# A change to a kernel

A Trainium2 kernel in raw Bass. Each change is traced through the code before it is run; then its result is given, and at the end why.

## The inputs

From the reference program:

~~~python
D_MODEL = 1024
BATCH = 1
SEQ = 2048
DEPTH = 1
D_MIX = D_MODEL
D_A = D_MIX // 4
D_B = D_MIX // 4
D_C = D_MIX // 2
A_HEADS = 4
A_HEAD_DIM = D_A // A_HEADS
SGU_CHUNK = 128
CONV_WIDTH = 31
C_HEADS = 4
C_HEAD_DIM = D_C // C_HEADS
HGRN_CHUNK = 64
LN_EPS = 1e-5
DEEPNORM_ALPHA = (2 * DEPTH) ** 0.25
DEEPNORM_BETA = (8 * DEPTH) ** -0.25
SPLIT_SIZES = (D_A, D_A, D_A, D_B, D_B, D_B, D_C, D_C, D_C, D_C)
D_IN = 3 * D_A + 3 * D_B + 4 * D_C
_first_inputs = first_inputs
_narrow_inputs = first_inputs
D_MIX_2 = D_MODEL
POOL_WINDOWS = (2, 4, 8, 16)
N_POOL_GROUPS = len(POOL_WINDOWS)
POOL_WIDTH = D_MIX_2 // 4
POOL_GROUP = POOL_WIDTH // N_POOL_GROUPS
DIFF_WIDTH = D_MIX_2 // 2
DIFF_HEAD_DIM = 64
DIFF_HEADS = DIFF_WIDTH // (2 * DIFF_HEAD_DIM)
SB_WIDTH = D_MIX_2 - POOL_WIDTH - DIFF_WIDTH
SB_HEAD_DIM = 64
SB_HEADS = SB_WIDTH // SB_HEAD_DIM
D_IN_2 = POOL_WIDTH + 3 * DIFF_WIDTH + 3 * SB_WIDTH
D_FF = -(-(8 * D_MODEL) // (3 * 256)) * 256
Q_BLOCK = 128
def setup_inputs(seed=0):
    out = dict(first_inputs(seed))
    for name, value in second_inputs(seed + 1).items():
        if name != "x":
            out[name + "_2"] = value
    return out
def setup_inputs(seed=0):
    import zlib
    import numpy as np
    out = dict(_drawn_inputs(seed))
    spreads = {}
    factors = {'lam_q2_2': 64.0, 'lam_k2_2': 64.0}
    for name, (base, spread) in spreads.items():
        noise = np.random.default_rng([zlib.crc32(name.encode()), seed]).standard_normal(out[name].shape)
        drawn = base * np.exp(spread * noise) if base else spread * noise
        out[name] = __import__('jax').numpy.asarray(drawn.astype(out[name].dtype))
    for name, factor in factors.items():
        out[name] = (out[name] * factor).astype(out[name].dtype)
    return out
~~~

## The kernel

This version passes the check below. Parts that the changes do not touch are left out, as marked.

~~~python
from contextlib import ExitStack
import concourse.bass as bass
from concourse import mybir
import numpy as np
ACT = mybir.ActivationFunctionType
ALU = mybir.AluOpType
AX = mybir.AxisListType
F32 = mybir.dt.float32
F32R = mybir.dt.float32r
BF16 = mybir.dt.bfloat16
I32 = mybir.dt.int32
S, D, T, F = 2048, 1024, 1024, 2816
# ... lines 13 to 31 left out
class Done:
    __slots__ = ("q", "fn", "waits", "used", "val", "dma")
    @property
    def sem(self):
        return self.dma[0] if self.dma else self.q.sem
    def value(self):
        return self.dma[1] if self.dma else self.val
def flat(waits):
    for w in waits:
        if w is None:
            continue
        if isinstance(w, (list, tuple)):
            yield from flat(w)
        else:
            yield w
class Queue:
    def __init__(self, sem):
        self.sem, self.ops = sem, []
    def __call__(self, fn, *waits):
        o = Done()
        o.q, o.fn, o.waits, o.used, o.val, o.dma = self, fn, list(flat(waits)), False, 0, None
        for w in o.waits:
# ... lines 54 to 56 left out
    def last(self):
        for o in reversed(self.ops):
            if not o.dma:
                return o
        return None
# ... lines 62 to 67 left out
    def emit(self, e):
        seen = {}
        for o in self.ops:
            need = {}
            for w in o.waits:
                k = id(w.sem)
                if k not in need or need[k][1] < w.value():
                    need[k] = (w.sem, w.value())
            for k, (sem, v) in need.items():
                if seen.get(k, 0) < v:
                    e.wait_ge(sem, v)
# ... lines 79 to 82 left out
            if o.dma:
                ins.then_inc(o.dma[0], 16)
            elif o.used:
                ins.then_inc(self.sem, 1)
class Slot:
    def __init__(self, ap=None, sem=None):
        self.ap, self.free, self.sem, self.n = ap, [], sem, 0
def take(slot):
    while slot.free is None:
        yield "blocked"
    w, slot.free = slot.free, None
    return w
def grab(slot):
    assert slot.free is not None
    w, slot.free = slot.free, None
    return w
def build(nc, xt, xr, w1, wo1, w2, wo2, wgu, wd, rep, par, sgu_t, lam, masks, rows, out):
    ctx = ExitStack()
    sem = lambda name: ctx.enter_context(nc.semaphore(name))
    sb = lambda name, shape, off, dt=F32: nc.alloc_sbuf_tensor_at(name, [128] + shape, dt, offset=off)
    PE, ACTQ, DVE, POOL, SP = (Queue(sem(n)) for n in ("s_pe", "s_act", "s_dve", "s_pool", "s_sp"))
    C0 = 1152
    off = C0
    R0 = C0 + 10752
# ... lines 107 to 131 left out
    SS = const("ss", [16])
    NB = const("nb", [12, 2, 2])
# ... lines 134 to 136 left out
    US = const("us", [2, 16])
# ... lines 138 to 140 left out
    RING = 3
    RH = sb("ring_hi", [RING, 1024], R0, F32R)
    RL = sb("ring_lo", [RING, 1024], R0 + 12288, F32R)
    RAW = sb("ring_raw", [3, 1024], R0 + 24576)
    A0 = R0 + 36864
    B0 = A0 + 65536
    W0 = B0 + 65536
    AH = sb("a_hi", [8, 1024], A0, F32R)
    AL = sb("a_lo", [8, 1024], A0 + 32768, F32R)
    BH = sb("b_hi", [8, 1024], B0, F32R)
    BL = sb("b_lo", [8, 1024], B0 + 32768, F32R)
# ... lines 152 to 158 left out
    SCT = sb("sct", [8, 128], B0)
    KT = sb("kt", [8, 128], B0 + 4096)
    TB = sb("tb", [1024], B0 + 32768)
    SBUF = sb("sstate", [8, 128], B0 + 32768 + 4096)
    HC = [sb(f"hc{i}", [1054], B0 + 20480 + 4224 * i) for i in range(2)]
    CT = sb("ct", [8, 256], B0 + 32768 + 20480)
    CS = sb("cs", [512], B0 + 32768 + 28672)
    CY = sb("cy", [512], B0 + 32768 + 30720)
    ACC = [sb(f"acc{i}", [1024], B0 + 8192 + 4096 * i) for i in range(2)]
    BG = [sb(f"bg{i}", [1024], B0 + 32768 + 8192 + 4096 * i) for i in range(2)]
    XR = sb("xres", [8, 1024], W0)
    HT1 = [sb(f"htmp{i}", [1024], o) for i, o in enumerate((W0 + 32768, A0, A0 + 32768))]
    REP = [sb(f"rep{i}", [1024], W0 + 36864 + 4096 * i) for i in range(3)]
    SH = [sb(f"sh{i}", [1024], A0 + 8192 + 8192 * i, F32R) for i in range(3)]
    SL = [sb(f"sl{i}", [1024], A0 + 12288 + 8192 * i, F32R) for i in range(3)]
    VST = sb("vst", [2, 8, 128], A0 + 40960)
    PX = [sb(f"px{i}", [1039], A0 + 49152 + 4160 * i) for i in range(3)]
    UB = (W0, B0)
    UK = [sb(f"uk{i}", [2, 2048], UB[i], F32R) for i in range(2)]
    UV = [sb(f"uv{i}", [16, 128], UB[i] + 16384) for i in range(2)]
    UQ = [sb(f"uq{i}", [2, 2, 512], (W0 + 24576, R0)[i], F32R) for i in range(2)]
    ROWB_B = [sb(f"rowb{i}", [2048], (B0 + 57344, W0 + 32768, W0 + 40960)[i]) for i in range(3)]
    ROWA_B = [sb(f"rowa{i}", [2048], B0 + 24576 + 8192 * i) for i in range(4)]
    ROWA_A = [sb(f"rowc{i}", [1024], B0 + 24576 + 4096 * i) for i in range(RA)]
    ROWB_A = [sb(f"rowd{i}", [1024], W0 + 32768 + 4096 * i) for i in range(4)]
    ORAW = [sb(f"oraw{i}", [8, 128], R0 + 8192 + 4096 * i) for i in range(2)]
    ATS = [sb(f"ats{i}", [512], R0 + 16384 + 2048 * i) for i in range(4)]
    wo_at = [[W0, W0 + 8192, B0 + 49152, W0 + 24576, W0 + 16384, B0 + 40960, B0 + 24576, B0 + 32768],
             [W0, W0 + 8192, W0 + 24576, W0 + 16384] + [B0 + 24576 + 8192 * i for i in range(4)]]
    WO = [[(sb(f"wo_h{hf}{k}", [1024], o, F32R), sb(f"wo_l{hf}{k}", [1024], o + 4096, F32R))
           for k, o in enumerate(at)] for hf, at in enumerate(wo_at)]
# ... lines 190 to 204 stand in the diff
    ONES = sb("ones", [128], W0 + 8192)
    RW = sb("rw", [512], W0 + 9216)
    LJ = sb("lj", [64], W0 + 12288)
    SM = sb("sm", [32], W0 + 13312)
    PSALL = ctx.enter_context(nc.psum_tensor("ps", [128, 4096], F32))
    PS = [PSALL[:, 512 * i:512 * i + 512] for i in range(8)]
    BK = [Slot(PS[i]) for i in range(8)]
    x1s = nc.dram_tensor("x1_scr", [16, 128, 1024], F32, kind="Internal").ap()
    ksc = nc.dram_tensor("k_scr", [6, 2, 128, 2048], F32, kind="Internal").ap()
    qsc = nc.dram_tensor("q_scr", [6, 2, 128, 1024], F32, kind="Internal").ap()
    vsc = nc.dram_tensor("v_scr", [6, 128, 16, 128], F32, kind="Internal").ap()
    dsems = {}
    def dma(q, key, dst, src, *waits):
        if key not in dsems:
            dsems[key] = [sem("d_" + key), 0, None]
        d = dsems[key]
        o = q(lambda e: e.dma_start(dst, src), d[2], *waits)
        d[1] += 16
        o.dma = (d[0], d[1])
        d[2] = o
        return o
    def engines():
        return [q.last() for q in (PE, ACTQ, DVE, POOL) if q.last()]
    def fence():
        return [q.last() for q in (PE, ACTQ, DVE, POOL) if q.last()] + [d[2] for d in dsems.values()]
    f32 = lambda ap: ap.bitcast(F32)
    act = lambda o, i, func, *w, **kw: ACTQ(lambda e: e.activation(o, i, func, **kw), *w)
    copy = lambda o, i, *w, **kw: act(o, i, ACT.Copy, *w, **kw)
    tt = lambda q, o, a, b, op, *w: q(lambda e: e.tensor_tensor(o, a, b, op=op), *w)
    ts = lambda q, o, a, s1, s2, op0, op1, *w: (
        q(lambda e: e.tensor_scalar(o, a, s1, s2, op0=op0, op1=op1), *w) if op1 is not None
# ... lines 236 to 238 left out
    mm = lambda o, l, r, start, stop, *w: PE(lambda e: e.matmul(o, l, r, start=start, stop=stop), *w)
    tr = lambda o, i, *w: PE(lambda e: e.transpose(o, i, IDF[0:i.shape[0], 0:i.shape[0]]), *w)
    def split(src, hi, lo, he, le, *waits):
        if he == "pool":
            a = ts(POOL, hi, src, 1.0, 0.0, ALU.mult, ALU.add, *waits)
        elif he == "act":
            a = copy(hi, src, *waits)
        else:
            a = ts(DVE, hi, src, 1.0, 0.0, ALU.mult, ALU.add, *waits)
        b = tt(POOL if le == "pool" else DVE, lo, src, f32(hi), ALU.subtract, a, *waits)
        return [a, b]
    def products(o, pairs, *waits, begin=True, end=True):
        n = len(pairs)
        for i, (ah, al, bh, bl, w) in enumerate(pairs):
            mm(o, ah, bh, begin and i == 0, False, w, *(waits if i == 0 else ()))
            mm(o, ah, bl, False, False)
            t = mm(o, al, bh, False, end and i == n - 1)
        return t
    def rsqrt(o, a, mul, eps, *waits):
        n = a.shape[1]
# ... lines 259 to 285 stand in the diff
            j["slot"], (hi, lo), waits = s, s.ap, grab(s)
            ptr["ring"] += 1
        else:
            g = j["gate"]() if j["gate"] else []
# ... lines 290 to 308 stand in the diff
            if not split_next():
                yield "blocked"
# ... lines 311 to 325 stand in the diff
            for p in range(parts):
# ... lines 327 to 334 stand in the diff
        nb = 0
        for name in ORDER2:
            for p in range(2 if name[1] == "v" else 1):
                job(f"w2{hf}{name}{p}", w2[nb])
                nb += 1
# ... lines 340 to 350 stand in the diff
    POOL(lambda e: e.memset(PH[:, :, :], 0.0))
    t_init = POOL(lambda e: e.memset(STATE[:, :, :], 0.0))
    gates["x0"] = []
    for _ in range(11):
        split_next()
    t_par = dma(ACTQ, "par", PT[:, :], par)
    t_sgu = dma(ACTQ, "sgu", WT[:, :, :], sgu_t.rearrange("p (h t) -> p h t", h=4))
    t_msk = dma(ACTQ, "msk", TMPC[:, :], masks)
    t_lam = dma(ACTQ, "lam", LAMT[:, :, :], lam.rearrange("p (h t) -> p h t", h=4))
    t_row = dma(ACTQ, "row", ROWT[0:1, :], rows)
    pre = {}
    def late():
        for _ in range(12):
            yield
        t_wt = POOL(lambda e: e.affine_select(WT[:, :, :], WT[:, :, :], [[0, 4], [1, 128]], ALU.is_ge, 0.0,
                                              base=0, channel_multiplier=-1), t_sgu)
# ... lines 367 to 371 left out
        t = tt(DVE, sg[0], pc("hg_lb"), pc("hg_lb"), ALU.subtract, t_par)
        t = act(sg[1], sg[0], ACT.Exp, t)
        t = DVE(lambda e: e.reciprocal(sg[2], sg[1]), t)
        t = tt(DVE, sg[3], sg[1], sg[2], ALU.mult, t)
        t = tt(DVE, LB[:, :], sg[3], sg[3], ALU.subtract, t)
        t_lb = ts(DVE, OML[:, :], LB[:, :], -1.0, 1.0, ALU.mult, ALU.add, t)
        a = stt(LJ[:, :], LAMT[:, 0, :], 1.0, LAMT[:, 1, :], ALU.mult, ALU.mult, t_lam, accum_out=SM[:, 24:25])
        b = stt(LJ[:, :], LAMT[:, 2, :], 1.0, LAMT[:, 3, :], ALU.mult, ALU.mult, a, accum_out=SM[:, 25:26])
        t = act(SM[:, 26:28], SM[:, 24:26], ACT.Exp, a, b)
        t = tt(DVE, SM[:, 28:29], SM[:, 26:27], SM[:, 27:28], ALU.subtract, t)
        t_nlam = ts(DVE, NLAM[:, :], SM[:, 28:29], 0.2, -1.0, ALU.add, ALU.mult, t)
        for _ in range(4):
# ... lines 384 to 394 left out
        BK[7].free, BK[6].free = [t], [t_b2]
        pre.update(idb=t_idb, mc=t_mc, ms=t_ms, dg=t_dg, lb=t_lb, nlam=t_nlam, b2=t_b2, wt=t_wt)
        pre["all"] = engines()
        yield
    def run(*threads):
        live = [[g, w] for g, w in threads]
        idle = 0
        while live:
# ... lines 403 to 414 left out
            assert idle < 40, "threads wait for each other"
    def first(hf, wbuf, wfree, ydone):
# ... lines 417 to 426 left out
        outs = [dsems[f"out{t}"][2] for t in (6, 7)] + [POOL.last()] if hf else []
        gts = Slot()
        gts.free = list(wfree) + outs
# ... lines 430 to 435 left out
        def feature(*names):
            for c in range(2):
                cs = slice(512 * c, 512 * c + 512)
                for name in names:
                    blk = yield from get(f"w1{hf}{name}0", 2 if name == names[-1] else 0)
                    wh, wl = blk["hl"]
# ... lines 442 to 458 left out
        def pair(name, dst, func, w0):
            b0 = yield from get(f"w1{hf}{name}0")
            b1 = yield from get(f"w1{hf}{name}1", 1)
            toks = []
            for tp in range(4):
                b, w = yield from bank()
                for s in range(2):
                    ti = 2 * tp + s
                    tc_ = slice(128 * ti, 128 * ti + 128)
# ... lines 468 to 487 left out
        def evac1(name, c, b, t):
            cs = slice(512 * c, 512 * c + 512)
# ... lines 490 to 541 left out
        def until(key, n=2):
            while len(ev.get(key, [])) < n:
                yield "blocked"
        def hgrn():
# ... lines 546 to 551 left out
            for h in range(4):
# ... lines 553 to 559 left out
                rdy = [t_k] + ev[f"q{h}"]
# ... lines 561 to 680 left out
                for g in range(2):
# ... lines 682 to 686 left out
                    cs = slice(512 * g, 512 * g + 512)
# ... lines 688 to 697 left out
                for g in range(2):
                    cs = slice(512 * g, 512 * g + 512)
# ... lines 700 to 716 left out
        def conv():
            hs, last, taps = [None, None], [None, None], [0, 0]
# ... lines 719 to 763 left out
            for i in range(2):
                for c in range(2):
# ... lines 766 to 770 left out
                    cs = slice(512 * c, 512 * c + 512)
# ... lines 772 to 777 left out
        def sgu():
# ... lines 779 to 791 left out
            for g in range(2):
                cs = slice(512 * g, 512 * g + 512)
# ... lines 794 to 936 left out
        at = dict(tile=0, a=0, b=0, turn=0)
# ... lines 938 to 972 left out
    def second(hf, hT, started, env):
# ... lines 974 to 976 left out
        vst, px, ns = Slot(), Slot(), [0]
# ... lines 978 to 989 left out
        def feature(names):
            at = {}
            for c in range(2):
                cs = slice(512 * c, 512 * c + 512)
                for name in names:
                    blk = yield from get(f"w2{hf}{name}0")
                    wh, wl = blk["hl"]
# ... lines 997 to 1018 left out
                    hi = copy(sh[:, cs], PS[b][:, :], t, ev[name, "w"])
                    lo = tt(DVE, sl[:, cs], PS[b][:, :], f32(sh[:, cs]), ALU.subtract, hi, ev[name, "w"])
# ... lines 1021 to 1033 left out
        def pair(name):
            b0 = yield from get(f"w2{hf}{name}0")
            b1 = yield from get(f"w2{hf}{name}1", 1)
            vw = yield from take(vst)
            es = []
            for tp in range(4):
                h = yield from hw((2 * tp, 2 * tp + 1))
                b, w = yield from bank()
                for s in range(2):
                    ti = 2 * tp + s
                    tc_ = slice(128 * ti, 128 * ti + 128)
# ... lines 1045 to 1076 left out
        def until(key, n=2):
            while len(ev.get(key, [])) < n:
                yield "blocked"
        def pool():
            for j in range(2):
# ... lines 1082 to 1085 left out
                rdy = [h] + ev[f"u{j}"]
                ph = ts(POOL, PH[:, j, :], e[:, 1024:1039], 1.0, 0.0, ALU.mult, ALU.add, rdy)
                t2 = tt(DVE, a[:, 0:1038], e[:, 0:1038], e[:, 1:1039], ALU.add, rdy, pw)
                if j == 0:
                    t4 = tt(DVE, b[64:128, 0:1036], a[64:128, 0:1036], a[64:128, 2:1038], ALU.add, t2, pw)
                    o0, o1, w0, w1_ = 14, 12, 2, 4
                    td = [t2, t4]
                else:
                    t4 = tt(DVE, b[:, 0:1036], a[:, 0:1036], a[:, 2:1038], ALU.add, t2, pw)
# ... lines 1095 to 1098 left out
                parts = []
# ... lines 1100 to 1113 left out
                for c in range(2):
# ... lines 1115 to 1118 left out
                    cs = slice(512 * c, 512 * c + 512)
# ... lines 1120 to 1128 left out
    def attention(hf, env):
# ... lines 1130 to 1133 left out
        loaded, qloaded = {}, {}
# ... lines 1135 to 1166 left out
        ROWA, ROWB = (ROWA_A, ROWB_A) if hf == 0 else (ROWA_B, ROWB_B)
        NA, NR = len(ROWA), len(ROWB)
# ... lines 1169 to 1180 left out
        def qk(st, r, b):
# ... lines 1182 to 1189 left out
            for c in range(0, wd_, 512):
                ww = min(512, wd_ - c)
                o = PSALL[:, 512 * j + c:512 * j + c + ww]
                ks = slice(1024 * b + c, 1024 * b + c + ww)
# ... lines 1194 to 1209 left out
        def score_units(st, fd):
            n, x = st["n"], st["x"]
            nblk = -(-n // 8)
            ra, rb = ROWA[x % NA], ROWB[x % NR]
# ... lines 1214 to 1225 left out
            def unit(r, b):
                t, src, sl, bk = qk(st, r, b)
                row, rf = ((ra, rowa[x % NA]), (rb, rowb[x % NR]))[r]
                e = DVE(lambda e_: e_.tensor_scalar(row[:, sl], src, -0.125, None, op0=ALU.mult, op1=ALU.min,
                                                    accum_out=NB[:, p, r, b:b + 1]), t, rf, fd, used.get(x - 12))
# ... lines 1231 to 1246 left out
        def combine(st, fd):
            x, L = st["x"], 128 * st["n"]
            ra, rb = ROWA[x % NA][:, 0:L], ROWB[x % NR][:, 0:L]
# ... lines 1250 to 1258 left out
        def stick(st):
            x, L = st["x"], 128 * st["n"]
            ra, rb = ROWA[x % NA], ROWB[x % NR]
# ... lines 1262 to 1292 left out
        def valued(fd):
            st, g, m, e, si = waiting.pop(0)
# ... lines 1295 to 1309 left out
            c1 = copy(ORAW[u % 2][:, i, vz], PS[b][:, vz], p, st["rl"], used.get(("oraw", u % 2, i // 4)), fd, scale=rl)
# ... lines 1311 to 1320 left out
        def value_units(st, fd):
            def unit(g):
                transposed(st, g, fd)
                while len(waiting) > 2:
                    valued(fd)
            return [lambda g=g: unit(g) for g in range(-(-st["n"] // 4))]
        def norm(st, g, fd):
# ... lines 1328 to 1334 left out
            c2 = act(ATS[si][:, :], ORAW[x][:, ts_, :].rearrange("p n v -> p (n v)"), ACT.Square,
                     used["ss", u, g], used.get(("ats", si)), fd)
            c3 = DVE(lambda e: e.tensor_reduce(US[:, x, ms], ATS[si][:, :].rearrange("p (n b) -> p n b", b=w),
# ... lines 1338 to 1344 left out
            def flip():
# ... lines 1346 to 1349 left out
                cs = slice(512 * g, 512 * g + 512)
                h_ = copy(AH[:, st["mt"], cs], PS[b][:, :], t, env["dense2d"], scale=g_)
# ... lines 1352 to 1357 left out
        def attend():
# ... lines 1359 to 1361 left out
            for s in ring:
                fd += yield from take(s)
            kbuf[1].free = list(env["dense2"])
            vbuf[1].free = list(env["dense2"])
            uqs[1].free = list(fd)
            N = len(steps)
            for x in range(N + LV):
                now[0] = x
                st = steps[x] if x < N else None
                mid = steps[x - 1] if 0 < x <= N else None
                old = steps[x - LV] if x >= LV else None
                if st:
                    while (st["u"], "k") not in loaded or (st["u"], st["i"] // 4) not in qloaded:
                        yield "blocked"
                A = score_units(st, fd) if st else []
                B = value_units(old, fd) if old else []
                order = [((k + 0.0) / len(A), 0, f) for k, f in enumerate(A)]
                order += [((k + 0.5) / len(B), 1, f) for k, f in enumerate(B)]
                if mid and mid["kind"] == "d":
                    order.append((-0.1, 2, lambda: exps(mid, 1, fd)))
                    order.append((0.3, 2, lambda: exps(mid, 0, fd)))
                    order.append((0.8, 2, lambda: combine(mid, fd)))
                elif mid:
                    order.append((-0.1, 2, lambda: stick(mid)))
                for _, _, f in sorted(order, key=lambda o: o[:2]):
                    f()
                    yield
                while tail and tail[0][0] <= x:
                    tail.pop(0)[1]()
                    yield
                while settle and settle[0][0] <= x:
                    _, k, v = settle.pop(0)
# ... lines 1394 to 1400 stand in the diff
                yield
                while settle:
                    _, k, v = settle.pop(0)
                    env["mix"][k] = v
                if len(tail) > 1:
                    tail.pop(0)[1]()
            env["attn"] = engines()
            for _ in range(8):
                yield
                while settle:
                    _, k, v = settle.pop(0)
                    env["mix"][k] = v
            for _, f in tail:
                f()
            for _, k, v in settle:
                env["mix"][k] = v
            for s in ring:
                s.free = engines()
# ... lines 1419 to 1487 stand in the diff
                bl.append(j)
            for t in range(8):
                tc_ = slice(128 * t, 128 * t + 128)
                for n in range(2):
# ... lines 1492 to 1502 stand in the diff
                    xacc[t][n] = [e]
                    BK[b].free = [e]
                if g == 10:
                    norm(t)
                    if t % 2:
                        last(t - 1)
                    if hf == 0 and t > 0 and ptr["split"] < where["w11glu10"]:
                        split_next()
                    if t and t % 2 == 0:
                        last(t - 1)
                if t % 2:
# ... lines 1514 to 1525 stand in the diff
            x = XR2[t][:, :]
            if t % 2:
                a = copy(x, x, fin[t], xacc[t], scale=RS[:, t:t + 1])
                a = tt(POOL, x, x, FG[:, :], ALU.mult, a, fin["fg"])
# ... lines 1530 to 1543 stand in the diff
        env = {"mix": {}}
        if hf == 0:
            wall = [j["done"] for j in jobs[:10]]
        else:
            wall = [q.last() for q in (PE, ACTQ, DVE)] + [dsems[f"out{t}"][2] for t in range(6)]
        ths = first(hf, wbuf, wall, ydone)
        class Ready:
            def __init__(self, d):
                self.d = d
            def __getitem__(self, k):
                return self.d[k]
        full = lambda d: all((k, c) in d for k in range(8) for c in range(2))
        def start1():
            if "sgu" not in ydone or "conv" not in ydone or not full(ydone):
                return None
            if "start1" not in env:
                env["start1"] = engines()
            return env["start1"]
        def start2():
            return env.get("attn")
# ... lines 1564 to 1567 left out
        def a1(p):
            env["a1"] = p
        def b1():
            env["o1"] = engines() + [spill[hf, t] for t in range(8)]
        after_hgrn = lambda: ydone["hgrn"] + wall if "hgrn" in ydone else None
        after_keys = lambda: env.get("qk")
        loads1 = [(t, after_hgrn) for t in range(4)] + [(-1, after_hgrn)] + [(t, start1) for t in (-2, -3, 4, 5, 6, 7)]
        loads2 = [(t, after_keys) for t in range(4)] + [(t, start2) for t in (-1, 4, 5, 6, 7)]
        p1 = project(hf, 1, BH, BL, ydone, begin1, start1, loads1, hT1, xd1, a1, b1)
        th2 = second(hf, hT1, lambda: "a1" in env, env)
        th3 = attention(hf, env)
        fth, a2, b2 = ffn(hf, hT2, xd2, env)
        p2 = project(hf, 2, AH, AL, env["mix"], begin2, start2, loads2, hT2, xd2, a2, b2)
        run(*([(late(), 1)] if hf == 0 else []), *ths, (p1, 1), *th2, *th3, (p2, 1), *fth)
        wbuf = env["w_end"]
    SP(None, [d[2] for d in dsems.values()])
# ... lines 1584 to 1602 left out
def layout(i):
# ... lines 1604 to 1612 left out
    gu = np.stack([f(i["w_gate_2"])[0], f(i["w_up_2"])[0]]).reshape(2, 8, 128, 22, 128)
# ... lines 1614 to 1668 left out
~~~

## The check

Each version is built for the chip and then run in the instruction-level simulator with its race detector on. The run must end, and the outputs must be finite and agree with the reference within bounds. A version can fail by a data race, a semaphore race, a deadlock, NaN or inf, wrong values, a read of memory that it has not written, or a refusal by the build. The simulator fills memory that was never written with NaN and refuses most reads of bytes that still belong to an earlier tile.

## Change 1, to the kernel above

~~~diff
--- before.py
+++ after.py
@@ -190,15 +190,20 @@
     XR2 = [sb(f"xres2{t}", [1024], B0 + 4096 * t + (32768 if t > 5 else 0)) for t in range(8)]
     HT2 = [sb(f"ht2{i}", [1024], W0 + 32768 + 4096 * i) for i in range(3)]
     REP2 = sb("rep2x", [1024], W0 + 45056)
-    AFH = sb("af_hi", [4, 1024], B0 + 24576, F32R)
-    AFL = sb("af_lo", [4, 1024], B0 + 40960, F32R)
-    WD = [(sb(f"wd_hi{i}", [1024], W0 + 8192 * i, F32R), sb(f"wd_lo{i}", [1024], W0 + 8192 * i + 4096, F32R))
-          for i in range(4)]
-    SIL = [sb(f"sil{i}", [512], W0 + 32768 + 2048 * i) for i in range(2)]
-    AT = [sb(f"at{i}", [512], W0 + 36864 + 2048 * i) for i in range(2)]
+    AFH = sb("af_hi", [2, 1024], B0 + 24576, F32R)
+    AFL = sb("af_lo", [2, 1024], B0 + 32768, F32R)
+    WD = [(sb(f"wd_hi{i}", [1024], B0 + 40960 + 8192 * i, F32R), sb(f"wd_lo{i}", [1024], B0 + 45056 + 8192 * i, F32R))
+          for i in range(2)]
+    TF = [(sb(f"tf_hi{i}", [4, 512], W0 + 16384 * i, F32R), sb(f"tf_lo{i}", [4, 512], W0 + 16384 * i + 8192, F32R))
+          for i in range(3)]
+    RHF, RLF = ([sb(f"{n}{i}", [1024], R0 + o + 4096 * i) for i in range(RING)] for n, o in (("rhf", 0), ("rlf", 12288)))
+    AHP, ALP = sb("a_hi_p", [8, 1024], A0), sb("a_lo_p", [8, 1024], A0 + 32768)
+    AFHP, AFLP = sb("af_hi_p", [2, 1024], B0 + 24576), sb("af_lo_p", [2, 1024], B0 + 32768)
+    TFP = [(sb(f"tf_hi_p{i}", [4, 512], W0 + 16384 * i), sb(f"tf_lo_p{i}", [4, 512], W0 + 16384 * i + 8192))
+           for i in range(3)]
     JUNK = sb("junk", [1024], W0 + 40960)
     FG = sb("fg", [1024], W0 + 45056)
-    XRAW = [sb(f"xraw{i}", [1024], B0 + 32768 + 4096 * i) for i in range(8)]
+    XRAW = [[sb(f"xraw{hf}{i}", [1024], (B0 + 32768, W0)[hf] + 4096 * i) for i in range(8)] for hf in range(2)]
     TMPC = sb("tmpc", [256], W0)
     LAMT = sb("lamt", [4, 64], W0 + 1024)
     ROWT = sb("rowt", [768], W0 + 2048)
@@ -259,27 +264,49 @@
         t = ts(POOL, o, a, mul, eps, ALU.mult, ALU.add, *waits)
         return tt(POOL, o, o, MHALF[:, 0:1].to_broadcast([128, n]), ALU.pow, t)
     jobs, where = [], {}
-    def job(name, src, dst=None, gate=None, eng=("pool", "pool"), raw=None):
+    def job(name, src, dst=None, gate=None, eng=("pool", "pool"), raw=None, wide=False, pair=0):
         where[name] = len(jobs)
-        jobs.append(dict(src=src, dst=dst, gate=gate, eng=eng, done=None, slot=None, raw=raw, own=raw is not None))
+        jobs.append(dict(src=src, dst=dst, gate=gate, eng=eng, done=None, slot=None, raw=raw, wide=wide, pair=pair,
+                         forms=[]))
     raw = [Slot(RAW[:, i, :]) for i in range(3)]
+    for i, r in enumerate(raw):
+        r.sem = f"raw{i}"
     ring = [Slot((RH[:, i, :], RL[:, i, :])) for i in range(RING)]
-    ptr = {"load": 0, "split": 0, "ring": 0, "raw": 0}
+    ptr = {"load": 0, "split": 0, "ring": 0}
+    wide = {"forms": None}
     def load_next():
         j = jobs[ptr["load"]]
         r, key = j["raw"], f"res{ptr['load'] % 8}"
+        if r is not None and r.free is None:
+            return False
         if r is None:
-            r, key = raw[ptr["raw"] % 3], f"raw{ptr['raw'] % 3}"
+            if wide["forms"] and not j["wide"] and wide["raw"] in raw:
+                raw.remove(wide["raw"])
+            r = raw[0]
             if r.free is None:
                 return False
-            ptr["raw"] += 1
+            key = r.sem
+            raw.append(raw.pop(0))
         j["raw"], j["loaded"] = r, dma(SP, key, r.ap, j["src"], grab(r))
         ptr["load"] += 1
         return True
+    half = []
     def split_next():
+        while half:
+            half.pop(0)()
+        while ptr["load"] < len(jobs) and load_next():
+            pass
+        if ptr["split"] == len(jobs):
+            return False
         n = ptr["split"]
         j = jobs[n]
+        if j["pair"]:
+            return combine_next(n, j)
+        if ptr["load"] <= n:
+            return False
         if j["dst"] is None:
+            if wide["forms"] and not narrow():
+                return False
             s = ring[ptr["ring"] % RING]
             if s.free is None:
                 return False
@@ -290,19 +317,93 @@
             if g is None:
                 return False
             (hi, lo), waits = j["dst"], g
-        while ptr["load"] <= n:
-            assert load_next()
-        he, le = j["eng"]
+        he, le = j["eng"][:2]
         src = j["raw"].ap
         if len(hi.shape) == 3:
             src = src.rearrange("p (a b) -> p a b", a=hi.shape[1])
+        j["hl"] = (hi, lo)
+        ptr["split"] += 1
+        if "later" in j["eng"]:
+            h_ = copy(hi, src, j["loaded"], waits)
+            def lower():
+                j["done"] = [h_, tt(POOL if le == "pool" else DVE, lo, src, f32(hi), ALU.subtract, h_, j["loaded"], waits)]
+                j["raw"].free = j["done"]
+            half.append(lower)
+            return True
         j["done"] = split(src, hi, lo, he, le, j["loaded"], waits)
-        j["hl"] = (hi, lo)
         j["raw"].free = j["done"]
-        ptr["split"] += 1
         while ptr["load"] < len(jobs) and load_next():
             pass
         return True
+    def widen():
+        if wide["forms"] is None:
+            z = [(ptr["ring"] + i) % RING for i in range(RING)]
+            parts = [[Slot((RH[:, i, h], RL[:, i, h])) for h in (slice(0, 512), slice(512, 1024))] for i in z[:2]]
+            parts.append([Slot(RHF[z[2]][:, 0:512]), Slot(RHF[z[2]][:, 512:1024]), Slot(RLF[z[2]][:, :])])
+            for s in parts[0] + parts[1] + parts[2]:
+                s.free = None
+            wide.update(forms=parts[0] + parts[1], n=0, left=list(zip(z, parts)))
+            wide["u"], wide["v"], wide["raw"] = parts[2]
+            wide["raw"].sem = "raw3"
+        while wide["left"] and ring[wide["left"][0][0]].free is not None:
+            i, part = wide["left"].pop(0)
+            w = grab(ring[i])
+            for s in part:
+                s.free = list(w)
+            if part[-1] is wide["raw"]:
+                raw.insert(0, wide["raw"])
+    def narrow():
+        every = wide["forms"] + [wide["u"], wide["v"], wide["raw"]]
+        if any(s.free is None for s in every):
+            return False
+        w = [list(flat(s.free)) for s in every]
+        z = [(ptr["ring"] + i) % RING for i in range(RING)]
+        ring[z[0]].free, ring[z[1]].free, ring[z[2]].free = w[0] + w[1], w[2] + w[3], w[4] + w[5] + w[6]
+        wide["forms"] = None
+        return True
+    def combine_next(n, j):
+        widen()
+        while ptr["load"] <= n:
+            if not load_next():
+                return False
+        if j["pair"] == 1:
+            ptr["split"] += 1
+            return True
+        k = len(j["forms"])
+        s = wide["forms"][wide["n"] % 4]
+        if s.free is None:
+            return False
+        waits = grab(s)
+        wide["n"] += 1
+        ra, rb = jobs[n - 1]["raw"].ap, j["raw"].ap
+        a1, a2, b1, b2 = ra[:, 0:512], ra[:, 512:1024], rb[:, 0:512], rb[:, 512:1024]
+        src = (a1, b2, a2, a1, b1, b2, a2)[k]
+        rdy = (jobs[n - 1], j, jobs[n - 1])[k]["loaded"] if k < 3 else j["sums"][k - 3]
+        j["forms"].append(dict(slot=s, hl=s.ap, done=split(src, *s.ap, "act", "pool", [rdy], waits)))
+        d = [f["done"] for f in j["forms"]]
+        if k == 1:
+            t1 = tt(POOL, b2, b1, b2, ALU.add, j["loaded"], d[1])
+            t3 = tt(POOL, b1, a1, b1, ALU.subtract, t1, jobs[n - 1]["loaded"])
+            t2 = tt(POOL, a1, b2, a1, ALU.subtract, t3, t1, d[0])
+            j["sums"] = [t2, t3, t1]
+        if k == 2:
+            j["sums"].append(tt(POOL, a2, a2, a1, ALU.subtract, j["sums"][0], d[2]))
+        if k == 6:
+            d = [f["done"] for f in j["forms"]]
+            jobs[n - 1]["raw"].free, j["raw"].free = [d[3], d[6]], [d[4], d[5]]
+            ptr["split"] += 1
+            while ptr["load"] < len(jobs) and load_next():
+                pass
+        return True
+    def getform(name, k, ahead=4):
+        n = where[name]
+        while len(jobs[n]["forms"]) <= k:
+            if not split_next():
+                yield "blocked"
+        for _ in range(ahead):
+            if not split_next():
+                break
+        return jobs[n]["forms"][k]
     def get(name, ahead=2):
         n = where[name]
         while ptr["split"] <= n:
@@ -311,15 +412,21 @@
         while ptr["split"] < min(len(jobs), n + ahead + 1):
             if not split_next():
                 break
+        if jobs[n]["done"] is None:
+            while half:
+                half.pop(0)()
         return jobs[n]
+    xraw = [[Slot(x[:, :]) for x in y] for y in XRAW]
+    for s in xraw[1]:
+        s.free = None
     gates = {}
     gate = lambda name: (lambda: gates.get(name))
     for hf in range(2):
         xj = lambda c, kp: job(f"x{hf}{c}{kp}", xt[hf, c, kp],
                                (AH[:, 2 * kp:2 * kp + 2, 512 * c:512 * c + 512],
                                 AL[:, 2 * kp:2 * kp + 2, 512 * c:512 * c + 512]),
-                               gate(f"x{hf}"), ("act", "dve"),
-                               Slot(XRAW[4 * c + kp][:, :]) if hf == 0 else None)
+                               gate(f"x{hf}"), ("act", "dve") + ("later",) * hf,
+                               xraw[hf][4 * c + kp])
         nb = 0
         for i, name in enumerate(ORDER1):
             parts = 2 if name in ("i0", "i1", "av0") else 1
@@ -327,8 +434,8 @@
                 job(f"w1{hf}{name}{p}", w1[nb])
                 nb += 1
             if i < 2:
-                for kp in range(4):
-                    xj(i, kp)
+                for kp in range(4 if hf == 0 else 8 * i):
+                    xj(*((i, kp) if hf == 0 else divmod(kp, 4)))
         for k, row in enumerate(ROWS1):
             job(f"wo1{hf}{k}", wo1[row], (AH[:, k, :], AL[:, k, :]) if k else None, gate(f"wo1{hf}"),
                 ("act", "dve") if k else ("pool", "pool"))
@@ -340,11 +447,13 @@
         for k, row in enumerate(ROWS2):
             job(f"wo2{hf}{k}", wo2[row], tuple(x[:, :] for x in WO[hf][k]), gate(f"wo2{hf}{k}"), ("act", "dve"))
         for g in range(11):
-            for m in range(4):
-                job(f"gu{hf}{g}{m}", wgu[4 * g + m])
+            for x in range(2):
+                for m in range(2):
+                    a, b = (x, m) if g == 0 else (m, x)
+                    job(f"gu{hf}{g}{x}{m}", wgu[4 * g + 2 * a + b], pair=m + 1 if g else 0, wide=True)
             for m in range(2):
-                s = 2 * (g % 2) + m
-                job(f"wd{hf}{g}{m}", wd[2 * g + m], (WD[s][0][:, :], WD[s][1][:, :]), gate(f"wd{hf}{g}"))
+                job(f"wd{hf}{g}{m}", wd[2 * g + m], (WD[m][0][:, :], WD[m][1][:, :]), gate(f"wd{hf}{g}"),
+                    ("act", ("pool", "dve")[m], "later"), wide=True)
     POOL(lambda e: e.memset(MHALF[:, :], -0.5))
     t_one = POOL(lambda e: e.memset(ONES[:, :], 1.0))
     POOL(lambda e: e.memset(CH[:, :, :], 0.0))
@@ -1394,7 +1503,7 @@
                     env["mix"][k] = v
                 if x == N - 1:
                     env["qk"] = grab(kbuf[1])
-                if x > N - 9 and ptr["split"] < where[f"gu{hf}00"]:
+                if x > N - 9 and ptr["split"] < where[f"gu{hf}000"]:
                     split_next()
             while waiting:
                 valued(fd)
@@ -1419,69 +1528,188 @@
         return [(qloader(), 1), (kloader(), 1), (vloader(), 1), (attend(), 1)]
     def ffn(hf, hT, xdone, env):
         ag = {}
-        sil = [Slot(SIL[i]) for i in range(2)]
-        atm = [Slot(AT[i]) for i in range(2)]
-        aslot = [Slot() for _ in range(2)]
-        for s in sil + atm + aslot:
-            s.free = None
-        nn = [0]
+        afree = Slot()
+        afree.free = None
         xacc = {}
         fin = {}
+        lo_, hi_ = slice(0, 512), slice(512, 1024)
+        XB, XP = ({"b11": (h[:, 0:4, lo_], l[:, 0:4, lo_]), "b21": (h[:, 4:8, lo_], l[:, 4:8, lo_]),
+                   "b12": (h[:, 0:4, hi_], l[:, 0:4, hi_]), "b22": (h[:, 4:8, hi_], l[:, 4:8, hi_]),
+                   "t1": (h[:, 0:4, hi_], l[:, 0:4, hi_]), "t2": t[0], "t3": t[1], "t4": t[2]}
+                  for h, l, t in ((AH, AL, TF), (AHP, ALP, TFP)))
+        xt_ = {}
         def after_a(p):
             fin["go"] = True
-            gates[f"wd{hf}0"] = gates[f"wd{hf}1"] = [p]
+            gates[f"wd{hf}0"] = [p]
         def after_b():
             f = engines()
-            for s in sil + atm + aslot:
-                s.free = list(f)
+            afree.free = list(f)
             for t in range(8):
                 xacc[t] = [[xdone[t]], [xdone[t]]]
-            fin["fg"] = dma(SP, "fg", FG[:, :], rep[4], f)
             fin["f"] = f
-        def up(g):
-            while "go" not in fin:
+        def forms():
+            while "f" not in fin:
                 yield "blocked"
-            toks = {}
-            aw = None
-            for m in range(2):
-                for c in range(2):
-                    cs = slice(512 * c, 512 * c + 512)
-                    tp, bb = [], []
-                    for x in range(2):
-                        blk = yield from get(f"gu{hf}{g}{2 * m + x}", 2 - x)
-                        while any(q not in hT for q in range(4 * c, 4 * c + 4)):
-                            yield "blocked"
-                        b = 2 * (nn[0] % 2) + x
-                        w = yield from take(BK[b])
-                        wh, wl = blk["hl"]
-                        t = products(PS[b][:, :], [
-                            (wh[:, 128 * k:128 * k + 128], wl[:, 128 * k:128 * k + 128], AH[:, k, cs], AL[:, k, cs], None)
-                            for k in range(8)], w, blk["done"], [hT[q] for q in range(4 * c, 4 * c + 4)])
-                        if c == 1:
-                            blk["slot"].free = [t]
-                        tp.append(t)
-                        bb.append(b)
-                        yield
-                    s, a = sil[nn[0] % 2], atm[nn[0] % 2]
-                    nn[0] += 1
-                    w = yield from take(s)
-                    e = act(s.ap[:, :], PS[bb[0]][:, :], ACT.Silu, tp[0], w)
-                    BK[bb[0]].free = [e]
-                    w = yield from take(a)
-                    q = tt(DVE, a.ap[:, :], s.ap[:, :], PS[bb[1]][:, :], ALU.mult, e, tp[1], w)
-                    BK[bb[1]].free = [q]
-                    s.free = [q]
-                    if aw is None:
-                        aw = yield from take(aslot[g % 2])
-                    k = 2 * (g % 2) + m
-                    toks[m, c] = split(a.ap[:, :], AFH[:, k, cs], AFL[:, k, cs], "act", "dve", q, aw)
-                    a.free = toks[m, c]
+            for z in range(2):
+                ks = slice(2 * z, 2 * z + 2)
+                b11h, b11l, b12h, b12l, b21h, b21l, b22h, b22l, t2h, t2l, t3h, t3l, t4h, t4l = (
+                    y[:, ks, :] for n in ("b11", "b12", "b21", "b22", "t2", "t3", "t4") for y in XP[n])
+                r2h, r2l, r3h, r3l, r4h, r4l = (y[:, ks, :] for n in ("t2", "t3", "t4") for y in XB[n])
+                a = tt(DVE, t3l, b22h, b12h, ALU.subtract, fin["f"])
+                b = tt(POOL, t4h, b22l, b12l, ALU.subtract, fin["f"])
+                yield
+                t3 = tt(DVE, t3l, t3l, t4h, ALU.add, a, b)
+                c3 = copy(r3h, t3l, t3)
+                yield
+                a = tt(DVE, t2l, t3l, b11h, ALU.add, t3, fin["f"])
+                l3 = tt(POOL, r3l, t3l, t3h, ALU.subtract, c3, a)
+                yield
+                t2 = tt(DVE, t2l, t2l, b11l, ALU.add, a)
+                c2 = copy(r2h, t2l, t2)
+                yield
+                a = tt(DVE, t4l, t2l, b21h, ALU.subtract, t2, fin["f"])
+                l2 = tt(POOL, r2l, t2l, t2h, ALU.subtract, c2, a)
+                yield
+                t4 = tt(DVE, t4l, t4l, b21l, ALU.subtract, a)
+                c4 = copy(r4h, t4l, t4, t3)
+                yield
+                l4 = tt(POOL, r4l, t4l, t4h, ALU.subtract, c4)
+                for n, d in (("t2", [c2, l2]), ("t3", [c3, l3]), ("t4", [c4, l4])):
+                    xt_.setdefault(n, []).extend(d)
+                yield
+            while "plain" not in fin:
+                yield "blocked"
+            for z in range(2):
+                ks = slice(2 * z, 2 * z + 2)
+                b22h, b22l, t2h, t2l, t1h, t1l = (y[:, ks, :] for n in ("b22", "t2", "t1") for y in XP[n])
+                r1h, r1l = (y[:, ks, :] for y in XB["t1"])
+                a = tt(DVE, t1l, b22h, t2h, ALU.subtract, fin["plain"], xt_["t2"], xt_["t3"])
+                yield
+                b = tt(DVE, t1h, b22l, t2l, ALU.subtract, fin["plain"], xt_["t2"], xt_["t3"])
+                yield
+                t1 = tt(DVE, t1l, t1l, t1h, ALU.add, a, b)
+                c1 = copy(r1h, t1l, t1)
+                l1 = tt(POOL, r1l, t1l, t1h, ALU.subtract, c1)
+                yield
+                xt_.setdefault("t1", []).extend([c1, l1])
+                yield
+        def plain():
+            toks, prods, pend = {}, {}, []
+            def finish(m, c, x, b, t):
+                z = slice(512 * c, 512 * c + 512)
+                a = AFLP[:, m, z]
+                if x == 0:
+                    e = act(a, PS[b][:, :], ACT.Silu, t, fin["f"])
+                    prods[m, c] = e
+                else:
+                    e = tt(DVE, a, a, PS[b][:, :], ALU.mult, prods[m, c], t)
+                    toks[m, c] = split(a, AFH[:, m, z], AFL[:, m, z], "act", "dve", e, fin["f"])
+                BK[b].free = [e]
+            for i, (m, c, x) in enumerate(((0, 0, 0), (0, 0, 1), (1, 0, 0), (0, 1, 0), (0, 1, 1), (1, 1, 0),
+                                           (1, 0, 1), (1, 1, 1))):
+                cs = slice(512 * c, 512 * c + 512)
+                blk = yield from get(f"gu{hf}0{m}{x}", 5 - 2 * m - x)
+                if i == 6:
+                    yield from getform(f"gu{hf}101", 1, 0)
+                while any(q not in hT for q in range(4 * c, 4 * c + 4)):
+                    yield "blocked"
+                w = yield from take(BK[i % 4])
+                wh, wl = blk["hl"]
+                t = products(PS[i % 4][:, :], [
+                    (wh[:, 128 * k:128 * k + 128], wl[:, 128 * k:128 * k + 128], AH[:, k, cs], AL[:, k, cs], None)
+                    for k in range(8)], w, blk["done"], [hT[q] for q in range(4 * c, 4 * c + 4)])
+                if c == 1:
+                    blk["slot"].free = [t]
+                pend.append((m, c, x, i % 4, t))
+                yield
+                while pend and "f" in fin:
+                    finish(*pend.pop(0))
+            ag[0] = toks
+            fin["plain"] = [t]
+        def winograd(g, x, between):
+            name = f"gu{hf}{g}{x}1"
+            n = [0]
+            def prod(b, tok, *waits):
+                f = yield from getform(name, n[0])
+                n[0] += 1
+                wh, wl = f["hl"]
+                h, l = XB[tok]
+                t = products(PS[b][:, :], [(wh[:, 128 * k:128 * k + 128], wl[:, 128 * k:128 * k + 128],
+                                            h[:, k, :], l[:, k, :], None) for k in range(4)],
+                             f["done"], fin["f"], xt_.get(tok), *waits)
+                f["slot"].free = [t]
+                return t
+            def at(m, c):
+                return (AFHP if x else AFLP)[:, m, 512 * c:512 * c + 512]
+            def finish(m, c, t):
+                z = slice(512 * c, 512 * c + 512)
+                a = AFLP[:, m, z]
+                if x == 0:
+                    toks[m, c] = [act(a, a, ACT.Silu, t)]
+                else:
+                    e = tt(DVE, a, a, at(m, c), ALU.mult, t, ag[g][m, c])
+                    h = copy(AFH[:, m, z], a, e)
+                    lows.append((m, c, z, a, h))
+            def lower():
+                while lows:
+                    m, c, z, a, h = lows.pop(0)
+                    toks[m, c] = [h, tt(DVE, AFL[:, m, z], a, f32(AFH[:, m, z]), ALU.subtract, h)]
+            toks, lows = {}, []
+            w = yield from take(BK[0])
+            while not all(len(xt_.get(k, [])) >= 4 for k in ("t2", "t3", "t4")):
+                yield "blocked"
+            p1 = yield from prod(0, "b11", w)
+            U, V = wide["u"], wide["v"]
+            while U.free is None:
+                widen()
+            u = copy(U.ap, PS[0][:, :], p1, grab(U))
+            BK[0].free = [u]
+            yield
+            if between is not None:
+                yield from between
+            aw = (yield from take(afree)) if x == 0 else []
+            w = yield from take(BK[1])
+            p4 = yield from prod(1, "t4", w)
+            yield
+            w = yield from take(BK[2])
+            p2 = yield from prod(2, "b21", w)
+            c11 = tt(DVE, at(0, 0), U.ap, PS[2][:, :], ALU.add, p2, u, aw)
+            BK[2].free = [c11]
+            finish(0, 0, c11)
+            yield
+            w = yield from take(BK[3])
+            p6 = yield from prod(3, "t2", w)
+            u = tt(DVE, U.ap, U.ap, PS[3][:, :], ALU.add, p6, u, c11)
+            BK[3].free = [u]
+            lower()
+            yield
+            w = yield from take(BK[2])
+            p7 = yield from prod(2, "t3", w)
+            v = tt(DVE, V.ap, U.ap, PS[2][:, :], ALU.add, p7, u, grab(V))
+            BK[2].free = [v]
+            c21 = tt(DVE, at(1, 0), V.ap, PS[1][:, :], ALU.subtract, v, p4, aw)
+            BK[1].free = [c21]
+            finish(1, 0, c21)
+            yield
+            w = yield from take(BK[0])
+            p5 = yield from prod(0, "t1", w)
+            c12 = tt(DVE, at(0, 1), U.ap, PS[0][:, :], ALU.add, p5, u, aw)
+            c22 = tt(DVE, at(1, 1), V.ap, PS[0][:, :], ALU.add, v, p5, aw)
+            U.free, V.free, BK[0].free = [v, c12], [c22, c21], [c22, c12]
+            lower()
+            finish(1, 1, c22)
+            yield
+            w = yield from take(BK[3])
+            p3 = yield from prod(3, "b22", w)
+            c12 = tt(DVE, at(0, 1), at(0, 1), PS[3][:, :], ALU.add, p3, c12)
+            BK[3].free = [c12]
+            lower()
+            finish(0, 1, c12)
+            lower()
             ag[g] = toks
-            if g == 10:
-                gates[f"x{hf + 1}"] = [t]
+            fin["wp"] = [p3]
+            yield
         def down(g):
-            while g not in ag:
-                yield "blocked"
             bl = []
             for m in range(2):
                 j = yield from get(f"wd{hf}{g}{m}", 0)
@@ -1492,11 +1720,8 @@
                     b = 4 + (2 * t + n) % 4
                     w = yield from take(BK[b])
                     ns = slice(512 * n, 512 * n + 512)
-                    pr = []
-                    for m in range(2):
-                        k = 2 * (g % 2) + m
-                        pr.append((AFH[:, k, tc_], AFL[:, k, tc_], WD[k][0][:, ns], WD[k][1][:, ns],
-                                   [ag[g][m, t // 4], bl[m]["done"]]))
+                    pr = [(AFH[:, m, tc_], AFL[:, m, tc_], WD[m][0][:, ns], WD[m][1][:, ns],
+                           [ag[g][m, t // 4], bl[m]["done"]]) for m in range(2)]
                     p = products(PS[b][:, :], pr, w)
                     xs = XR2[t][:, ns]
                     e = tt(DVE, xs, xs, PS[b][:, :], ALU.add, p, xacc[t][n])
@@ -1514,12 +1739,16 @@
                     yield
             if g == 10:
                 last(7)
-            aslot[g % 2].free = [p]
-            gates[f"wd{hf}{g + 2}"] = [p]
+                while hf == 0 and ptr["split"] < where["w11glu10"] and split_next():
+                    pass
+                while half:
+                    half.pop(0)()
+            afree.free = [p]
+            gates[f"wd{hf}{g + 1}"] = [p]
         def norm(t):
             if t == 0:
                 env["w_end"] = engines()
-            a = act(JUNK[:, :], XR2[t][:, :], ACT.Square, xacc[t], fin.get("j"), fin["f"], accum_out=SS[:, t:t + 1])
+            a = act(JUNK[:, :], XR2[t][:, :], ACT.Square, xacc[t], fin.get("j"), fin["wp"], accum_out=SS[:, t:t + 1])
             fin["j"] = a
             fin[t] = [a, rsqrt(RS[:, t:t + 1], SS[:, t:t + 1], 1.0 / D, 1e-6, a)]
         def last(t):
@@ -1530,14 +1759,24 @@
             else:
                 a = stt(x, x, RS[:, t:t + 1], FG[:, :], ALU.mult, ALU.mult, fin[t], fin["fg"], xacc[t])
             dma(SP, f"out{t}", out[hf * T + 128 * t:hf * T + 128 * t + 128, :], x, a)
-        def ups():
-            for g in range(11):
-                yield from up(g)
-        def downs():
-            for g in range(11):
-                yield from down(g)
-            env["w_end"] = env["w_end"] + [PE.last()]
-        return [(ups(), 1), (downs(), 1)], after_a, after_b
+        def main():
+            while "go" not in fin:
+                yield "blocked"
+            yield from plain()
+            for g in range(1, 11):
+                yield from winograd(g, 0, down(g - 1))
+                yield from winograd(g, 1, None)
+            gates[f"x{hf + 1}"] = fin["wp"]
+            if hf == 0:
+                for s in xraw[1]:
+                    s.free = fin["wp"]
+            fin["fg"] = dma(SP, "fg", FG[:, :], rep[4], fin["wp"])
+            for _ in range(2 if hf == 0 else 0):
+                split_next()
+            yield from down(10)
+            env["w_end"] = env["w_end"] + [PE.last()] + [jobs[where[f"x1{c}{kp}"]]["done"] for c in range(2)
+                                                         for kp in range(4) if hf == 0]
+        return [(main(), 1), (forms(), 2)], after_a, after_b
     wbuf = None
     for hf in range(2):
         ydone, hT1, hT2, xd1, xd2 = {}, {}, {}, {}, {}
~~~

### Trace

1. Hunks in order.
   - Layout: `AFH`/`AFL` shrink to two blocks (B0+24576, B0+32768). `WD` becomes two pairs at B0+40960..57344. `TF` takes W0..W0+49152, with F32 aliases. `XRAW[1]` sits at W0..W0+32768.
   - Loader: `load_next` may refuse, `half` defers low parts, and `widen`/`narrow` cut the ring into four 512-wide forms, `U`, `V` and a fourth raw buffer "raw3".
   - Jobs: half 1 loads x after two weights. The gate/up jobs of g>0 become pairs.
   - `ffn`: group 0 plain, groups 1 to 10 seven products each for gate and for up, on banks 0-3. `down` runs between, on banks 4-7.
   - Tail: x of half 1 is prefetched in `down(10)`.

2. Algebra. For g>0 `a, b = (m, x)` gives wgu[4g+2m+x], so ra and rb are the two row blocks of one of gate/up. The `combine_next` sources are a1=A11, b2=A22, a2=A12, then S2=S1-A11 in a1, S3=A11-A21 in b1, S1=A21+A22 in b2, S4=A12-S2 in a2. Products are taken in the order b11, t4, b21, t2, t3, t1, b22. `forms` makes T3=B22-B12, T2=T3+B11, T4=T2-B21, T1=B22-T2=B12-B11. Then C11=P1+P2, C21=P1+P6+P7-P4, C22=P1+P6+P7+P5, C12=P1+P6+P5+P3. Every sign agrees with Winograd's scheme.

3. In-place sums on the raw pair. t1 waits `d[1]`; t3 waits t1; t2 waits t3, t1, `d[0]`; S4 waits t2 and `d[2]`. Does rb come free too early? t2 reads b2, while the free list is `[d[4], d[5]]`. The low part of d[4] is a later Pool instruction; each Q7 core runs its shares in order and completion needs all eight cores (the Trainium skill's GPSIMD reference), and the s_pool count includes t2. Covered.

4. Widening. Group 0 uses jobs 00, 01, 10 in three ring slots, and 11 in the slot that 00 leaves. `widen` then has z = slots of 01, 10, 11. The first two are freed at i=4 and i=5, and give the four forms. The third is freed at i=7, `if c == 1: blk["slot"].free = [t]`. So `while U.free is None: widen()` in `winograd(1,0)` cannot loop forever. Later trips find U freed by `U.free, V.free, BK[0].free = ...`. No endless build loop.

5. Narrowing. Could "raw3" stay in `raw` after `narrow`? The first narrow ring job is loaded before it is split, because `if ptr["load"] <= n: return False` precedes `narrow()`; that load runs `raw.remove(wide["raw"])`. `narrow` also demands that all seven parts be free, and returns their tokens to the ring.

6. Job order against gates. `winograd(2,0)` needs wd1 split, whose gate is set at the end of `down(0)`, run inside `winograd(1,0)`. In general wd(g-1) needs `down(g-2)`, always earlier; wd10 needs `down(9)`, run in `winograd(10,0)`. A wd raw is released by `lower`, which the next `split_next` or `get` pops. No cycle appears.

7. AF buffer, now single. In x=0, c11, c21, c12 and c22 wait `aw`, taken after `down(g-1)` set `afree.free = [p]`. In x=1 `aw` is empty and AFH is written; c11 waits p2, a PE product issued after that `down`, and MATMULs complete in program order (the Trainium skill's TensorE page). The multiply waits the SiLU token `ag[g][m, c]`; `copy(AFH...)` waits the multiply, and the low part waits the copy. All four `lows` are drained before `ag[g] = toks`.

8. U, V and banks. c11 waits the ACT copy `u`; the in-place U update waits u and c11; v waits the new u and `grab(V)`; c21 and c22 read V after v. Bank 0 is freed by both its readers, bank 1 by c21, bank 2 by c11 and then v, bank 3 by u and then c12. Each instruction has at most one PSUM input, the other operand being SBUF. Legal.

9. `forms` in place. t3l is overwritten by l3 only after c3 and the T2 add that reads it. c4 waits t3 before covering t4h. T1 overwrites b12 after `fin["plain"]` and the t2/t3 tokens. Every matmul operand is finally written through an F32R view.

10. Is `t1` awaited at trace time? The block in `winograd` checks only t2, t3 and t4; `prod(0, "t1", w)` uses whatever `xt_.get("t1")` holds. After the check passes, `forms` needs about eight resumptions to list all four T1 tokens. `main` yields after p1, at least four times in `down(0)` (odd t), and after p4, p2, p6, p7: about nine. `forms` is given weight 2. The body of `run` is left out; with a weight meaning steps per round, T1 is listed well in time. Thin at equal turns, but enough.

11. `plain` before `fin["f"]`. Products i=0..2 can hold banks 0-2 until `after_b`; i=3 waits hT 4..7. At i=4 bank 0 is needed, and `finish` runs only after a yield with "f" present. Since i=3 already required the last hT, `after_b` should have come by then. The project lines, with their banks and calls, are left out; the old code held banks 0 and 1 at that point, and bank 2 is new. Open on the printed lines.

12. Moved WD. The `wd0` gate is `after_a`'s p. B0+40960..57344 previously held WO blocks (k=5, 2 in half 0; k=6, 7 in half 1), read by the projection's matmuls as the W0 blocks were. If p is the last projection matmul, they are covered alike; the line that calls it is left out.

13. Tail. `XRAW[1]`, `FG` and `JUNK` overlap TF, and each waits `fin["wp"]`, the last p3, behind every TF and AH reader. The x1 splits wait `gates["x1"]`, the same token. `down(10)` drains the splits and `half` before `env["w_end"]` collects their `done`, so half 1 waits before reusing W0. Loads of keys "res" fall on eight consecutive jobs, hence distinct semaphores, and each key chains on its previous DMA.

14. Weighing. No printed line is shown to fail. The riskiest new access is the t1 product, closed by the yield count of step 10 and weight 2; next is the bank holding of step 11, whose project lines are unseen. The added sums cost some fp32 rounding, with hi/lo pairs kept everywhere, so wrong values look unlikely. The forecast is a pass.

Verdict before the run: it passes the check (chance of passing: 72 in 100).

### Result

The version read memory that it had not written, or went out of bounds.

~~~text
RuntimeError: Attempt to read data for sbuf tensor a_lo_p_213 (id: 170) accessed memory that's potentially conflicting with
  - a_lo_77 (line 102, 
~~~

## Trying a fix

The message is cut. Its first line names the tensor read, `a_lo_p`, which is `ALP`; the next names the earlier tensor on those bytes, `a_lo`, which is `AL`. `hT` operands were written through `AH`/`AL`, but `forms` takes `b11` to `b22` from `XP`, so `b = tt(POOL, t4h, b22l, b12l, ...)` reads `AL`'s bytes through `ALP`. The added second tensors at one address set this off; `f32` bitcasts would not. The same slip recurs where `l2`, `l3`, `l4` and `l1` read a high part through its alias just after a copy into `r2h`, `r3h`, `r4h` or `r1h`, and where T1 reads finished T2. Each read must name its bytes' last writer. Plain temporaries may keep their aliases, as in `AFHP`/`AFLP`, because they are written and read there before the final F32R write.

~~~diff
--- before.py
+++ after.py
@@ -1553,6 +1553,7 @@
             for z in range(2):
                 ks = slice(2 * z, 2 * z + 2)
-                b11h, b11l, b12h, b12l, b21h, b21l, b22h, b22l, t2h, t2l, t3h, t3l, t4h, t4l = (
-                    y[:, ks, :] for n in ("b11", "b12", "b21", "b22", "t2", "t3", "t4") for y in XP[n])
+                b11h, b11l, b12h, b12l, b21h, b21l, b22h, b22l = (
+                    f32(y[:, ks, :]) for n in ("b11", "b12", "b21", "b22") for y in XB[n])
+                t2h, t2l, t3h, t3l, t4h, t4l = (y[:, ks, :] for n in ("t2", "t3", "t4") for y in XP[n])
                 r2h, r2l, r3h, r3l, r4h, r4l = (y[:, ks, :] for n in ("t2", "t3", "t4") for y in XB[n])
                 a = tt(DVE, t3l, b22h, b12h, ALU.subtract, fin["f"])
@@ -1563,5 +1564,5 @@
                 yield
                 a = tt(DVE, t2l, t3l, b11h, ALU.add, t3, fin["f"])
-                l3 = tt(POOL, r3l, t3l, t3h, ALU.subtract, c3, a)
+                l3 = tt(POOL, r3l, t3l, f32(r3h), ALU.subtract, c3, a)
                 yield
                 t2 = tt(DVE, t2l, t2l, b11l, ALU.add, a)
@@ -1569,10 +1570,10 @@
                 yield
                 a = tt(DVE, t4l, t2l, b21h, ALU.subtract, t2, fin["f"])
-                l2 = tt(POOL, r2l, t2l, t2h, ALU.subtract, c2, a)
+                l2 = tt(POOL, r2l, t2l, f32(r2h), ALU.subtract, c2, a)
                 yield
                 t4 = tt(DVE, t4l, t4l, b21l, ALU.subtract, a)
                 c4 = copy(r4h, t4l, t4, t3)
                 yield
-                l4 = tt(POOL, r4l, t4l, t4h, ALU.subtract, c4)
+                l4 = tt(POOL, r4l, t4l, f32(r4h), ALU.subtract, c4)
                 for n, d in (("t2", [c2, l2]), ("t3", [c3, l3]), ("t4", [c4, l4])):
                     xt_.setdefault(n, []).extend(d)
@@ -1582,5 +1583,6 @@
             for z in range(2):
                 ks = slice(2 * z, 2 * z + 2)
-                b22h, b22l, t2h, t2l, t1h, t1l = (y[:, ks, :] for n in ("b22", "t2", "t1") for y in XP[n])
+                b22h, b22l, t2h, t2l = (f32(y[:, ks, :]) for n in ("b22", "t2") for y in XB[n])
+                t1h, t1l = (y[:, ks, :] for y in XP["t1"])
                 r1h, r1l = (y[:, ks, :] for y in XB["t1"])
                 a = tt(DVE, t1l, b22h, t2h, ALU.subtract, fin["plain"], xt_["t2"], xt_["t3"])
@@ -1590,5 +1592,5 @@
                 t1 = tt(DVE, t1l, t1l, t1h, ALU.add, a, b)
                 c1 = copy(r1h, t1l, t1)
-                l1 = tt(POOL, r1l, t1l, t1h, ALU.subtract, c1)
+                l1 = tt(POOL, r1l, t1l, f32(r1h), ALU.subtract, c1)
                 yield
                 xt_.setdefault("t1", []).extend([c1, l1])
~~~

Every read in `forms` now names the tensor that last wrote its bytes: bitcasts of `AH`, `AL` and `TF` for finished operands, aliases only for unfinished sums. Addresses, tokens and arithmetic stay as they were, so no space or count changes. The alias reads of `AFLP` follow alias writes and should pass. The main risk is a second fault later in the feed-forward part, which the run had barely entered when it stopped: T1's timing, the loader or the tail. Chance of passing: 70 in 100.

The patched version passed the check.

The patched version passed, so every refused read is gone, including those after the reported one, though no hunk was tested alone. It was not run on a chip. Addresses, waits and arithmetic are unchanged: the patch quiets the check for a program that does the same as before. It gives up no overlap and no part of the change.

## Why change 1 failed

The rule comes from the check: it refuses most reads of bytes that belong to another tensor, even one overlaying the same address. Before the change, the printed `split` read its high part as `f32(hi)`, a bitcast of the tensor just written.

The patch changes names, not addresses or waits. The offsets and sizes coincide and `f32` only reinterprets bits, so by the code a chip would read the same bytes (not run); only the checker objects.

The trace in hindsight. Step 9 is where the fault was missed, though its sentences hold. It followed waits inside `forms` and closed on "Every matmul operand is finally written through an F32R view", which concerns writes by name but never asks under which name `b22l`, `b12l` or `t3h` are read. Step 1 had even recorded the "F32 aliases". It was assumed that overlaying tensors share their written state. The printed code pointed the other way: the only printed write to `ALP` is T1's, in blocks 0:4, while `b22` lies in 4:8.

Step 14 therefore ranked the wrong access as riskiest, and its "No printed line is shown to fail" does not stand: the first trip of `forms` is printed. Steps 10 and 11 treated the T1 listing and the bank holding as the thin places; neither is what the message reports, and the patched version leaves both unchanged and passes. The other aliases do hold: `AFLP`, `AFHP`, `U` and `V` are written under the name by which they are read.

To carry over. When a change adds a second tensor over existing bytes to get another dtype, check for each read under either name that the last write used that same name, or that the read is a bitcast of the written tensor. Correct waits do not answer this question.
